# A change to a kernel

A Trainium2 kernel in raw Bass. Each change is traced through the code before it is run; then its result is given, and at the end why.

## The inputs

From the reference program:

~~~python
D_MODEL = 1024
BATCH = 1
SEQ = 512
DEPTH = 2
GRID_W = 64
CTX_LEN = 256
N_EVEN = (DEPTH + 1) // 2
N_ODD = DEPTH // 2
N_MOD = 6
ATT_WIDTH = D_MODEL // 2
HY_WIDTH = D_MODEL - ATT_WIDTH
ATT_V_DIM = 128
ATT_HEADS = ATT_WIDTH // ATT_V_DIM
ATT_QK_DIM = ATT_V_DIM // 2
Q_COLS = ATT_HEADS * 2 * ATT_QK_DIM
K_COLS = ATT_HEADS * 2 * ATT_QK_DIM
V_COLS = ATT_HEADS * ATT_V_DIM
KV_START = Q_COLS
HY_START = Q_COLS + K_COLS + V_COLS
HY_COLS = 3 * HY_WIDTH
IN_COLS = HY_START + HY_COLS
Q_BLOCK = 128
ROPE_BASE = 10000.0
HY_POS_EMB = 33
HY_FILTER_HIDDEN = 64
HY_SHORT_CONV = 3
HY_DECAY_TARGET = 1e-2
HY_FAST_DECAY_PCT = 0.3
HY_SLOW_DECAY_PCT = 1.5
HY_FILTER_STD = 0.005
POOL_WINDOWS = (2, 4, 8, 16)
POOL_GROUPS = len(POOL_WINDOWS)
POOL_GROUP_DIM = D_MODEL // POOL_GROUPS
D_FF = 4 * D_MODEL
NORM_EPS = 1e-6
SUBLN_EPS = 1e-5
LRU_WIDTH = D_MODEL
LRU_BLOCKS = 8
LRU_BLOCK_W = LRU_WIDTH // LRU_BLOCKS
CONV_W = 4
LRU_C = 8.0
MLA_HEADS = 8
QK_NOPE = 128
QK_ROPE = 64
def setup_inputs(seed=0):
    out = dict(first_inputs(seed))
    for name, value in second_inputs(seed + 1).items():
        if name != "x":
            out[name + "_2"] = value
    return out
def setup_inputs(seed=0):
    import zlib
    import numpy as np
    out = dict(_drawn_inputs(seed))
    spreads = {}
    factors = {'norm1_g': 3.292,
     'mix_b_out': 6.543,
     'lam_q1': 7.462,
     'lam_k1': 3.005,
     'lam_q2': 8.0,
     'lam_k2': 6.724,
     'subln_g': 5.003,
     'hy_conv_b': 8.0,
     'hy_pos_b1': 8.0,
     'hy_freq1': 8.0,
     'hy_pos_b2': 7.807,
     'hy_freq2': 8.0,
     'pool_scale': 4.847,
     'conv_b_2': 4.994,
     'lru_ba_2': 47.095,
     'lru_bx_2': 21.934,
     'q_norm_g_2': 8.0,
     'kv_norm_g_2': 8.0,
     'final_norm_g_2': 26.456}
    for name, (base, spread) in spreads.items():
        noise = np.random.default_rng([zlib.crc32(name.encode()), seed]).standard_normal(out[name].shape)
        drawn = base * np.exp(spread * noise) if base else spread * noise
        out[name] = jnp.asarray(drawn.astype(out[name].dtype))
    for name, factor in factors.items():
        out[name] = (out[name] * factor).astype(out[name].dtype)
    return out
~~~

## The kernel

This version passes the check below. Parts that the changes do not touch are left out, as marked.

~~~python
import math
import numpy as np
import concourse.bass as bass
from concourse import mybir
D, T, C = 1024, 512, 256
P = 128
KD = D // P
FF = 4 * D
F2 = -(-8 * D // (3 * 256)) * 256
SLOT = 2048
RING = 3
ADA_COLS = 384
# ... lines 13 to 18 left out
HEADS1, HEADS2 = 4, 8
# ... lines 20 to 53 left out
        self.index, self.name, self.slots, self.kt, self.mt = index, name, slots, kt, mt
# ... lines 55 to 58 left out
        self.ada = {}
# ... lines 60 to 63 left out
        st = Stage(i, *s)
        st.slot0, st.evac0, st.staged0, st.taken0 = slot, evac, staged, taken
# ... lines 66 to 71 left out
    for (i, s), count in zip(((0, 0), (0, 1), (1, 0), (1, 1), (2, 0), (2, 1)) + tuple((3, s) for s in range(5)),
                             (1, 1, 1, 1, 4, 4, 2, 2, 2, 1, 1)):
# ... lines 74 to 81 left out
        for st, s in section:
# ... lines 83 to 86 left out
        for (st, s), (after, t) in zip(section, section[1:]):
# ... lines 88 to 94 left out
        self.index, self.st, self.g0 = index, st, st.slot0
        self.buf, self.col = shift
        self.apart = apart
class Signal:
    def __init__(self, nc, ctx, name, step=1):
        self.sem = ctx.enter_context(nc.semaphore(name))
        self.step, self.raised, self.seen = step, 0, {}
    def next(self, me, n=1):
        self.seen[me.name] = self.seen.get(me.name, 0) + n
        return self.seen[me.name] * self.step
class Engine:
    def __init__(self, nc, ctx, name):
        self.name, self.e, self.last = name, None, None
        self.done = Signal(nc, ctx, f"{name}_done")
    def count(self, ins, sig):
        sig.raised += 1
        self.last = (sig, sig.raised)
        return ins
    def own(self):
        sig, n = self.last
        return sig.sem, n * sig.step
def build(nc, a, out):
# ... lines 117 to 121 left out
    with ctx:
        base0 = (nc.sbuf_base + 31) // 32 * 32
        total = (nc.sbuf_bytes_remaining - 64) // 4
        ctx.enter_context(nc.sbuf_tensor("slab", [P, total], f32))
        cursor = [base0]
        def place(name, shape, dt=f32, at=None):
            size = 4 * int(np.prod(shape[1:]))
            where = cursor[0] if at is None else at
            if at is None:
                cursor[0] += (size + 31) // 32 * 32
                assert cursor[0] <= base0 + 4 * total, (name, cursor[0])
            return nc.alloc_sbuf_tensor_at(name, list(shape), dt, offset=where)
        h = place("residual", [P, KD, T])
# ... lines 135 to 140 stand in the diff
        xl = place("x_lo", [P, KD, T], f32r, at=xz_at)
# ... lines 142 to 148 stand in the diff
        big = place("big", [P, 32, T])
        ada_at = cursor[0]
        ada_w = place("ada_w", [P, 2, 4 * ADA_COLS])
        extra = place("extra", [P, 6, T], at=ada_at)
        staging = place("staging", [P, 2, T])
        rstd = place("rstd", [P, T])
        sq = place("squares", [P, 2, T])
        t1 = place("t1", [P, T])
        ones = place("ones", [P, P])
        ident = place("ident", [P, P])
# ... lines 159 to 172 left out
        warm = place("warm", [P, 1])
# ... lines 174 to 180 left out
        lamp, eps6, eps5, lame, neglam, postg = (cols[:, 0:2], cols[:, 2:3], cols[:, 3:4], cols[:, 4:6],
                                                 cols[:, 6:7], cols[:, 7:8])
        fb = cols[:, 8:10]
# ... lines 184 to 186 left out
        ps = ctx.enter_context(nc.psum_tensor("psum", [P, 8, T], f32))
        def B(i, n=T):
            return ps[:, i, 0:n]
        def V(name, j=0, n=1, p=P):
            return vec[0:p, VEC[name][0] + j:VEC[name][0] + j + n]
        signals = {}
        def S(name, step=1):
            if name not in signals:
                signals[name] = Signal(nc, ctx, name, step)
            return signals[name]
        def L(name):
            return S(name, 16)
        w_loaded = [L("w_loaded%d" % r) for r in range(RING)]
        w_hi_ready, w_split = S("w_hi_ready"), S("w_split")
        slots = [(st, s) for st in stages for s in range(st.slots)]
# ... lines 202 to 206 left out
        slot_done = S("slot_done")
        evacuated = S("evacuated")
        staging_used = S("staging_used")
        x_ready = S("x_ready")
        ada_loaded = [L("ada_loaded0"), L("ada_loaded1")]
        first_rows = first_home[:, :, :]
        first_loaded = [L("first_loaded%d" % b) for b in range(ADA_DEEP)]
        first_w = big[:, 4:28, :].rearrange("p a t -> p (a t)").rearrange("p (b h n) -> p b h n", b=ADA_DEEP, h=2)
# ... lines 215 to 221 stand in the diff
            (hybrid[0][0], (0, 0), False), (hybrid[0][5], (0, 24), True),
            (hybrid[1][0], (1, 0), False), (hybrid[1][5], (1, 24), True)))]
        site_of = {x.g0: x for x in sites}
        merged = sites[2]
# ... lines 226 to 244 left out
        w_q = extra[:, 4:6, :].rearrange("p a t -> p (a t)")[:, 0:768].rearrange("p (k n) -> p k n", k=2)
        w_k, w_v = extra[:, 5, 256:512], shift_acc[:, :]
        ahead = {2: (0, 1), 3: (2, 3), 4: (4, 5), 5: (6, 7), 6: (8,)}
        LRU_W = small[:, 0:4, :].rearrange("p a t -> p (a t)").rearrange("p (g n) -> p g n", g=16)
        steps1 = [(hd, q) for hd in range(HEADS1) for q in range(T // P)]
        def rows1(n):
# ... lines 251 to 256 stand in the diff
        def _(eng):
            me = engines["sync"]
            me.e = eng
            def load(dst, src, sig):
                me.count(eng.dma_start(dst, src).then_inc(L(sig).sem, 16), L(sig))
            def load_first_ada(n):
# ... lines 263 to 265 left out
                for half in range(2):
                    eng.dma_start(first_w[:, b, half, :], a["ada0"][2 * n + half]).then_inc(first_loaded[b].sem, 16)
            def load_ada(layer, c, n, half):
                if n:
                    eng.wait_ge(ada_read.sem, 2 * n + half - 1)
                eng.dma_start(ada_w[:, half, :], a["ada%d" % layer][2 * c + half]).then_inc(ada_loaded[half].sem, 16)
            def load_slot(st, s):
                g = st.slot0 + s
                if g >= RING:
                    eng.wait_ge(slot_done.sem, g - RING + 1)
                eng.dma_start(raw[:, g % RING, 0:st.floats], a["w%d" % st.index][s]).then_inc(w_loaded[g % RING].sem, 16)
                if g >= 2:
                    before, b = slots[g - 2]
                    for layer, c, n, half in before.ada.get(b, []):
                        load_ada(layer, c, n, half)
            def load_stage(st, first=0):
                for s in range(first, st.slots):
                    load_slot(st, s)
            load(vec[:], a["vec"], "vec_loaded")
            load_first_ada(0)
            for half in range(2):
                k4 = slice(4 * half, 4 * half + 4)
                load(h[:, k4, :], a["xT"].rearrange("(k p) t -> p k t", p=P)[:, k4, :], "x_loaded%d" % half)
# ... lines 289 to 295 left out
            load_slot(mixed[0], 1)
            load(big[:, 28:30, :], a["rope1"].rearrange("b p t -> p b t"), "rope1_loaded")
            load(big[:, 30, :], a["v_bias"], "vbias_loaded")
            load_slot(mixed[1], 0)
# ... lines 300 to 320 stand in the diff
            load_slot(mlp1[0], 3)
            load(small[:, 4, :].bitcast(i32), a["pos2"], "pos2_loaded")
            for st in mlp1:
                load_stage(st, 4 if st is mlp1[0] else 0)
            load_slot(mlp2[0], 0)
            load_slot(mlp2[0], 1)
            eng.wait_ge(slot_done.sem, stages[9].slot0)
# ... lines 328 to 354 left out
            eng.wait_ge(L("stored").sem, 16 * (KD))
        @block.tensor
        def _(eng):
            me = engines["tensor"]
            me.e = eng
            mm = nc.tensor.matmul
# ... lines 361 to 406 left out
            def ada_column(n):
                for j in range(3):
                    at = 3 * (n % 2) + j
# ... lines 410 to 412 left out
            def first_ada(n):
                eng.wait_ge(first_loaded[n % ADA_DEEP].sem, 32 * (n // ADA_DEEP + 1))
                for kk in range(KD):
                    q, at = 32 * (kk % 4), kk % 4 * ADA_COLS
# ... lines 417 to 419 left out
            def turn(n):
# ... lines 421 to 458 left out
            def first_sum_of(n):
                eng.wait_ge(S("sq_summed").sem, 1 if n == T else 2)
                mm(B(6 if n == T else 7, n), ones[:], first_norms[n][0], start=True, stop=True).then_inc(S("first_summed").sem, 1)
            eng.wait_ge(S("consts_ready").sem, S("consts_ready").next(me))
            me.count(mm(ps[:, 6, 0:2], ones[0:64, :], lamp[0:64, :], start=True, stop=True).then_inc(S("lam_sums").sem, 1), S("lam_sums"))
# ... lines 464 to 472 left out
            me.count(turn(CTX_ADA_N - 1).then_inc(S("ada_turned").sem, 1), S("ada_turned"))
# ... lines 474 to 477 left out
            def scores1(n):
                hd, q = steps1[n]
                for c in range(2):
                    eng.wait_ge(S("exp1").sem, max(0, 2 * (n - 1) + c + 1))
# ... lines 482 to 486 left out
            eng.wait_ge(L("ident_loaded").sem, L("ident_loaded").next(me))
            def values1(hd):
                eng.wait_ge(S("turned1").sem, 4 * hd + 4)
                eng.wait_ge(S("head1").sem, hd)
                for j in range(KEYS1 // P):
                    ins = mm(B(6), big[:, 10 + j, hd * P:(hd + 1) * P], small[:, j, :], start=j == 0, stop=j == 5)
# ... lines 493 to 505 stand in the diff
                eng.wait_ge(S("turned1").sem, max(0, n))
                for j in range(KEYS1 // P):
# ... lines 508 to 553 stand in the diff
            eng.wait_ge(L("pool_loaded").sem, L("pool_loaded").next(me, 2))
            for n in range(KD):
                g, m = n // 2, n % 2
                eng.wait_ge(S("pooled").sem, 2 * g + 2)
                eng.wait_ge(S("pool_used").sem, max(0, n - 1))
                for k in range(2):
                    at = (2 * g + k) * 256 + m * P
# ... lines 561 to 564 left out
            for l in range(2):
                products(hybrid[l][0], xh, xl)
                eng.wait_ge(L("lru_loaded").sem, L("lru_loaded").next(me))
                gates = [(st, s) for st in hybrid[l][1:4] for s in range(st.slots)]
                for n, (st, s) in enumerate(gates):
                    if n < KD:
                        t, bank = n, 4 + 2 * (n % 2)
# ... lines 572 to 575 left out
                        mm(B(bank + 1), LRU_W[:, 8 + t, :], big[:, t, :], start=True, stop=True).then_inc(S("gates_out").sem, 1)
                    if n == KD:
# ... lines 578 to 580 left out
                        mm(B(5), ones[:], latent2, start=True, stop=True).then_inc(S("latents_summed").sem, 1)
# ... lines 582 to 584 left out
                def proj2(pair, o):
                    if o == 0:
                        eng.wait_ge(L("proj_loaded").sem, L("proj_loaded").next(me, 3))
# ... lines 588 to 647 left out
        def _(eng):
# ... lines 649 to 671 left out
            def tile_part(m, site=None):
                before = sum_added.seen.get("scalar", 0)
                if site is merged:
# ... lines 675 to 677 left out
                    act(sq[:, 1, :] if m else t1[:], h[:, m, :], ACT.Square,
                        scale=V("final_g", m)).then_inc(part_squared.sem, 1)
# ... lines 680 to 687 left out
            def root(site=None):
                eng.wait_ge(S("root_used").sem, S("root_ready").raised)
                eng.wait_ge(S("ssq_ready").sem, S("ssq_ready").next(me))
                me.count(act(rstd[:], B(6), ACT.Sqrt, bias=eps12[:] if site is merged else eps6,
                             scale=1.0 / D).then_inc(S("root_ready").sem, 1), S("root_ready"))
# ... lines 693 to 709 left out
            def split_hi(g):
                st = slots[g][0]
                r = g % RING
                eng.wait_ge(w_loaded[r].sem, 16 * (g // RING + 1))
                act(wh[:, r, 0:st.floats], raw[:, r, 0:st.floats], ACT.Copy).then_inc(w_hi_ready.sem, 1)
# ... lines 715 to 735 left out
            def angle_sine(st, s):
                if st is mlp1[1] and s in (2, 4):
                    eng.wait_ge(S("angles2").sem, S("angles2").next(me))
                    at = small[:, 5 if s == 2 else 6, :]
# ... lines 740 to 782 left out
            me.count(act(lame, ps[:, 6, 0:2], ACT.Exp).then_inc(S("lam_exp").sem, 1), S("lam_exp"))
# ... lines 784 to 800 left out
            stage(mixed[1], lambda s, o, r, dst: act(
                dst[:, 0:T if o < 2 else C], B(2 * r + o) if o < 2 else B(4 + 2 * r + o - 2, C), ident_f,
                bias=V("mix_b_in", 4 + 2 * s + o % 2)))
# ... lines 804 to 806 left out
            def exps1(n):
                for c in range(2):
# ... lines 809 to 815 left out
                    me.count(act(dst, ps[:, 2 * c:2 * c + 2, :].rearrange("p a t -> p (a t)")[:, 0:KEYS1],
                                         ACT.Exp, bias=negmax[:, 2 * (n % 2) + c:2 * (n % 2) + c + 1], scale=64 ** -0.5,
                                         accum_out=sums[:, 2 * (n % 2) + c:2 * (n % 2) + c + 1]).then_inc(S("exp1").sem, 1), S("exp1"))
                    eng.wait_ge(*me.own())
            def osq1(hd):
# ... lines 821 to 835 stand in the diff
                me.count(act(small[:, 0:6, q * P:(q + 1) * P],
                                        ps[:, 4:6, :].rearrange("p a t -> p (a t)")[:, 0:KEYS1].rearrange("p (j t) -> p j t", t=P),
                                        ACT.Copy).then_inc(S("turned1").sem, 1), S("turned1"))
                eng.wait_ge(*me.own())
# ... lines 840 to 873 stand in the diff
                evacuate(mixed[4], s, lambda s, o, r, dst: act(dst, B(2 * r + o), ident_f, bias=bias_out[:, 2 * s + o:2 * s + o + 1]))
                for m in (2 * s, 2 * s + 1):
                    eng.wait_ge(staging_used.sem, mixed[4].staged0 + m + 1)
# ... lines 877 to 885 left out
            for l in range(2):
                scaled_his(sites[2 + 2 * l])
                stage(hybrid[l][0], lru_in)
                def lru_gates(t):
                    n, bank = KD * l + t, 4 + 2 * (t % 2)
# ... lines 891 to 894 left out
                    if t == 1:
                        eng.wait_ge(staging_used.sem, hybrid[l][0].staged0 + KD)
                    me.count(act(tanh_of[t % 2], B(bank), ACT.Sigmoid, bias=V("ba%d" % l, t)).then_inc(me.done.sem, 1), me.done)
                    act(big[:, 29 + t % 2, :], B(bank + 1), ACT.Sigmoid, bias=V("bx%d" % l, t)).then_inc(S("gates_read").sem, 1)
                    eng.wait_ge(*me.own())
                    act(tanh_of[t % 2], tanh_of[t % 2], ACT.Tanh, scale=decay4[:, n:n + 1]).then_inc(S("tanh_ready").sem, 1)
                def lru_root(t):
                    eng.wait_ge(S("m2_ready").sem, KD * l + t + 1)
                    act(extra[:, 1 + t % 2, :], extra[:, 1 + t % 2, :], ACT.Sqrt, scale=-1.0).then_inc(S("m_ready").sem, 1)
# ... lines 904 to 908 left out
                def latent_roots():
                    eng.wait_ge(S("latents_summed").sem, l + 1)
                    eng.wait_ge(S("root_used").sem, S("root_ready").raised)
                    act(rstd[:], B(4), ACT.Sqrt, bias=eps6, scale=0.5 / P)
                    act(latent2, B(5), ACT.Sqrt, bias=eps6, scale=1.0 / P).then_inc(S("latent_roots").sem, 1)
# ... lines 914 to 973 left out
        def _(eng):
# ... lines 975 to 978 left out
                eng.wait_ge(S("root_ready").sem, S("root_ready").next(me))
# ... lines 980 to 1080 left out
            def reduce_angle(dst, x, turn, scratch, p=P):
                me.count(v.tensor_scalar(scratch, x, 1.0 / (2 * math.pi), float(turn), ALU.mult, ALU.add).then_inc(me.done.sem, 1), me.done)
                eng.wait_ge(*me.own())
                me.count(v.tensor_scalar(scratch, scratch, ROUND, None, ALU.add).then_inc(me.done.sem, 1), me.done)
                eng.wait_ge(*me.own())
                me.count(v.tensor_scalar(scratch, scratch, ROUND, None, ALU.subtract).then_inc(me.done.sem, 1), me.done)
                eng.wait_ge(*me.own())
                me.count(v.scalar_tensor_tensor(dst, scratch, -TWO_PI_HI, x, ALU.mult, ALU.add).then_inc(me.done.sem, 1), me.done)
                eng.wait_ge(*me.own())
                me.count(v.scalar_tensor_tensor(dst, scratch, -TWO_PI_MID, dst, ALU.mult, ALU.add).then_inc(me.done.sem, 1), me.done)
                eng.wait_ge(*me.own())
                me.count(v.scalar_tensor_tensor(dst, scratch, -TWO_PI_LO, dst, ALU.mult, ALU.add).then_inc(me.done.sem, 1), me.done)
                eng.wait_ge(*me.own())
                if turn:
                    me.count(v.tensor_scalar(dst, dst, turn * 2 * math.pi, None, ALU.add).then_inc(me.done.sem, 1), me.done)
                    eng.wait_ge(*me.own())
                return v.tensor_scalar(dst, dst, SIN_MAX, -SIN_MAX, ALU.min, ALU.max)
            def split_lo(g):
                st = slots[g][0]
                r, n = g % RING, st.floats
                eng.wait_ge(w_hi_ready.sem, g + 1)
                v.tensor_tensor(wl[:, r, 0:n], raw[:, r, 0:n], wh[:, r, 0:n].bitcast(f32), ALU.subtract).then_inc(w_split.sem, 1)
# ... lines 1103 to 1120 left out
            def ada_products(layer, n, half):
                c = sc2[:, :, 0] if layer < 2 else V("c_2", 0, 8)
                eng.wait_ge(ada_loaded[half].sem, 16 * (n + 1))
                for k in range(4):
                    w = ada_w[:, half, k * ADA_COLS:(k + 1) * ADA_COLS]
                    kk, to = 4 * half + k, acc_of(n)
# ... lines 1127 to 1138 left out
            def ada_store(layer, c, n):
                at = 3 * (n % 2)
# ... lines 1141 to 1358 left out
            def max1(n):
                for c in range(2):
                    at = 2 * (n % 2) + c
                    eng.wait_ge(S("scores1").sem, S("scores1").next(me))
                    me.count(v.reduce_max(rowmax[:, at:at + 1], ps[:, 2 * c:2 * c + 2, :].rearrange("p a t -> p (a t)")[:, 0:KEYS1], AX).then_inc(me.done.sem, 1), me.done)
                    eng.wait_ge(*me.own())
                    me.count(v.tensor_scalar(negmax[:, at:at + 1], rowmax[:, at:at + 1], -(64 ** -0.5), None, ALU.mult).then_inc(S("negmax1").sem, 1), S("negmax1"))
                    eng.wait_ge(*me.own())
            def combine1(n):
                at = 2 * (n % 2)
                eng.wait_ge(S("exp1").sem, S("exp1").next(me, 2))
                me.count(v.reciprocal(rsum[:, at:at + 2], sums[:, at:at + 2]).then_inc(me.done.sem, 1), me.done)
                eng.wait_ge(*me.own())
                me.count(v.tensor_tensor(rsum[:, at + 1:at + 2], rsum[:, at + 1:at + 2], neglam, ALU.mult).then_inc(me.done.sem, 1), me.done)
                eng.wait_ge(*me.own())
                me.count(v.tensor_scalar(rows1(n), rows1(n), rsum[:, at:at + 1], None, ALU.mult).then_inc(me.done.sem, 1), me.done)
# ... lines 1375 to 1378 left out
            def head1(hd):
                inverse_root()
                me.count(v.tensor_tensor(t1[:], B(6), rstd[:], ALU.mult).then_inc(me.done.sem, 1), me.done)
                eng.wait_ge(*me.own())
                me.count(v.tensor_scalar(t1[:], t1[:], postg, None, ALU.mult).then_inc(S("root_used").sem, 1), S("root_used"))
                eng.wait_ge(*me.own())
                me.count(v.tensor_copy(xh[:, hd, :], t1[:]).then_inc(S("head1").sem, 1), S("head1"))
# ... lines 1386 to 1447 stand in the diff
                split(xh[:, 4 + j, :], xl[:, 4 + j, :], t1[:])
            eng.wait_ge(ada_stored.sem, LATE_N)
            gains(gain[:, :], mods[:, 0, 32:40], V("norm2_g0", 0, 8))
            add_out(mixed[4], (0, 16), sites[0])
# ... lines 1452 to 1462 left out
            eng.wait_ge(L("pool_loaded").sem, L("pool_loaded").next(me, 2))
            Z = PAD
            for k in range(KD):
                g = k // 2
                row = pads[:, 0, :]
                me.count(v.scalar_tensor_tensor(row[:, Z:Z + T], h[:, k, :], gain[:, k:k + 1], rstd[:], ALU.mult, ALU.mult).then_inc(me.done.sem, 1), me.done)
# ... lines 1469 to 1471 left out
                cur, nxt, half = row, 1, 0
# ... lines 1473 to 1644 left out
def layouts(i):
# ... lines 1646 to 1662 left out
    freq = (p % 64) // 32 * 16 + p % 16
# ... lines 1664 to 1682 left out
        for half in range(2):
# ... lines 1684 to 1686 left out
    for n in range(2):
        w = i["w_in_2"][n]
        kr = w[:, 1408:1472][:, order]
# ... lines 1690 to 1692 left out
        for half in range(2):
            ws += [both[:, half * F2:(half + 1) * F2], i["w_ffn_out_2"][n][half * F2 // 2:(half + 1) * F2 // 2]]
    for n, (w, (name, slots, kt, mt)) in enumerate(zip(ws, _STAGES)):
# ... lines 1696 to 1728 left out
        .reshape(2, P, 384) for q in range(4)]) for n in range(2)]))
# ... lines 1730 to 1745 left out
~~~

## The check

Each version is built for the chip and then run in the instruction-level simulator with its race detector on. The run must end, and the outputs must be finite and agree with the reference within bounds. A version can fail by a data race, a semaphore race, a deadlock, NaN or inf, wrong values, a read of memory that it has not written, or a refusal by the build. The simulator fills memory that was never written with NaN and refuses most reads of bytes that still belong to an earlier tile.

## Change 1, to the kernel above

~~~diff
--- before.py
+++ after.py
@@ -135,6 +135,7 @@
         first_at = cursor[0]
         first_home = place("first_rows", [P, CTX_ADA_N, ADA_COLS])
         xh = place("x_hi", [P, KD, T], f32r, at=first_at)
+        taps_sum = place("taps_sum", [P, 4, T], at=first_at + 4 * 4 * T)
         cursor[0] = first_at + 4 * KD * T
         xz_at = cursor[0]
         xz = place("x_mod", [P, KD, T])
@@ -142,7 +143,9 @@
         raw_at = cursor[0]
         raw = place("w_raw", [P, RING, SLOT])
         wl = place("w_lo", [P, RING, SLOT], f32r, at=raw_at)
+        wh_at = cursor[0]
         wh = place("w_hi", [P, RING, SLOT], f32r)
+        ring_f = place("ring_f32", [P, RING, 4, T], at=wh_at)
         small_at = cursor[0]
         small = place("small", [P, 8, T])
         big_at = cursor[0]
@@ -215,7 +218,7 @@
         ada_used, acc_ready, ada_cols = S("ada_used"), S("acc_ready"), S("ada_cols")
         ada_read, ada_stored = S("ada_read"), S("ada_stored")
         mixed, mlp1, mlp2 = stages[0:5], stages[5:9], stages[9:13]
-        apart = (0, 1)
+        apart = (0, 1, mixed[4].slot0, mixed[4].slot0 + 1)
         hybrid = [stages[13:22], stages[22:31]]
         sites = [Site(n, *x) for n, x in enumerate((
             (mlp1[0], (0, 24), True), (mlp2[0], (1, 24), False),
@@ -251,6 +254,35 @@
             e = big[:, 24:27, :] if n % 2 == 0 else extra[:, 0:3, :]
             return e.rearrange("p a t -> p (a t)")[:, 0:KEYS1]
         other1 = extra[:, 3:6, :].rearrange("p a t -> p (a t)")[:, 0:KEYS1]
+        ring_in = [raw[:, r, :].rearrange("p (a t) -> p a t", a=4) for r in range(RING)]
+        decay, dft_sin, dft_cos = ring_in
+        u_cols, u_spec = ring_f[:, 0], (ring_f[:, 1], ring_f[:, 2])
+        taps_diff = xz[:, 4:8, :]
+        sin_back = taps_diff
+        hidden1, hidden2 = big[0:64, 27, :], big[0:64, 31, :]
+        filter_w = staging[0:64, :, :]
+        k_spec = ([small[:, 6, :], small[:, 7, :], staging[:, 0, :], staging[:, 1, :]], [big[:, 27 + f, :] for f in range(4)])
+        K_ORDER = ((11, 1, 0, 0), (12, 0, 1, 0), (13, 0, 0, 1), (13, 1, 1, 1), (14, 0, 0, 2), (14, 1, 1, 2),
+                   (15, 0, 0, 3), (15, 1, 1, 3))
+        fill_at = {}
+        def fill_of(n):
+            a = {0: ("angle", 0), 1: ("turn", 1), 2: ("angle", 1)}.get(n)
+            b = {0: ("turn", 0), 1: ("turn", 2), 2: ("turn", 3), 12: ("last",)}.get(n)
+            if 4 <= n < 12:
+                a = ("tap", (n - 4) // 2, (n - 4) % 2)
+            if 3 <= n < 11:
+                b = ("u", (n - 3) // 4, (n - 3) % 4)
+            for m, late, part, f in K_ORDER:
+                if m == n and late:
+                    b = ("k", part, f)
+                elif m == n:
+                    a = ("k", part, f)
+            return a, b
+        for n, (hd, q) in enumerate(steps1):
+            for name in (fill_of(n)[0], ("osum", hd - 1) if hd and q == 1 else None, fill_of(n)[1]):
+                if name:
+                    fill_at[name] = len(fill_at) + 1
+        fill_at["osum", HEADS1 - 1] = len(fill_at) + 1
         pads = small[:, 0:4, :].rearrange("p a t -> p (a t)")[:, 0:3 * (T + 2 * PAD)].rearrange("p (b n) -> p b n", b=3)
         block = ctx.enter_context(nc.Block())
         @block.sync
@@ -300,21 +332,27 @@
             load(ident[:], a["ident"], "ident_loaded")
             load(causal[:], a["causal"], "causal_loaded")
             load_stage(mixed[1], 1)
-            for st in mixed[2:4]:
-                load_stage(st)
-            load_slot(mixed[4], 0)
-            load_slot(mixed[4], 1)
-            eng.wait_ge(S("head1").sem, HEADS1)
-            load(big[:, 0:4, :], a["dft_cos"].rearrange("(k p) t -> p k t", p=P), "dft_loaded")
-            load(big[:, 4:8, :], a["dft_sin"].rearrange("(k p) t -> p k t", p=P), "dft_loaded")
+            load_stage(mixed[2])
+            hy, out1 = mixed[3], mixed[4]
+            load_stage(hy)
             load(small[0:33, 6, 0:64], a["pos_w1"], "filter_loaded")
-            load(extra[0:33, 0, :], a["pos_z"], "filter_loaded")
+            load(small[0:33, 7, :], a["pos_z"], "filter_loaded")
             load(small[0:64, 6, 64:128], a["pos_w2"], "filter_loaded")
-            load(small[0:64, 4:6, :], a["pos_w3"].rearrange("p (a n) -> p a n", a=2), "filter_loaded")
-            load(small[:, 0:4, :], a["decay"].rearrange("(k p) t -> p k t", p=P), "filter_loaded")
-            eng.wait_ge(S("taps").sem, 4)
-            load(small[:, 4:8, :], a["dft_sin_back"].rearrange("(k p) t -> p k t", p=P), "dft_back_loaded")
-            load_stage(mixed[4], 2)
+            eng.wait_ge(slot_done.sem, hy.slot0 + 4)
+            load(decay, a["decay"].rearrange("(k p) t -> p k t", p=P), "decay_loaded")
+            eng.wait_ge(slot_done.sem, hy.slot0 + 5)
+            load(dft_sin, a["dft_sin"].rearrange("(k p) t -> p k t", p=P), "dft_loaded")
+            eng.wait_ge(slot_done.sem, hy.slot0 + 6)
+            load(dft_cos, a["dft_cos"].rearrange("(k p) t -> p k t", p=P), "dft_loaded")
+            eng.wait_ge(staging_used.sem, out1.staged0)
+            load(filter_w, a["pos_w3"].rearrange("p (a n) -> p a n", a=2), "filter_w_loaded")
+            eng.wait_ge(S("taps_used").sem, 4)
+            load_slot(out1, 0)
+            eng.wait_ge(S("fill_out").sem, fill_at["k", 1, 3])
+            load(sin_back, a["dft_sin_back"].rearrange("(k p) t -> p k t", p=P), "dft_back_loaded")
+            load_slot(out1, 1)
+            eng.wait_ge(S("conv_out").sem, 4)
+            load_stage(out1, 2)
             load_slot(mlp1[0], 0)
             load_slot(mlp1[0], 1)
             load_slot(mlp1[0], 2)
@@ -493,13 +531,81 @@
                 me.count(ins.then_inc(S("values1").sem, 1), S("values1"))
             def osum1():
                 eng.wait_ge(S("osq1").sem, S("osq1").next(me))
-                me.count(mm(B(7), ones[:], sq[:, 0, :], start=True, stop=True).then_inc(S("osum1").sem, 1), S("osum1"))
+                fill_free()
+                filled(mm(B(7), ones[:], sq[:, 0, :], start=True, stop=True))
+            def fill_free():
+                eng.wait_ge(S("fill_read").sem, S("fill_out").raised)
+            def filled(ins):
+                me.count(ins.then_inc(S("fill_out").sem, 1), S("fill_out"))
+            def turn_u(j):
+                fill_free()
+                for t in range(4):
+                    ins = nc.tensor.transpose(ps[:, 7, t * P:(t + 1) * P], big[:, 20 + j, t * P:(t + 1) * P], ident[:])
+                filled(ins)
+            def filter_layer(n):
+                fill_free()
+                if n == 0:
+                    eng.wait_ge(L("filter_loaded").sem, L("filter_loaded").next(me, 3))
+                    filled(mm(ps[0:64, 7, :], small[0:33, 6, 0:64], small[0:33, 7, :], start=True, stop=True))
+                else:
+                    eng.wait_ge(S("sines").sem, 1)
+                    filled(mm(ps[0:64, 7, :], small[0:64, 6, 64:128], hidden1, start=True, stop=True))
+            def taps(t, half):
+                fill_free()
+                if t == 0 and half == 0:
+                    eng.wait_ge(L("filter_w_loaded").sem, L("filter_w_loaded").next(me))
+                    eng.wait_ge(S("sines").sem, 2)
+                filled(mm(B(7), hidden2[:, t * P:(t + 1) * P], filter_w[:, half, :], start=True, stop=True))
+            def spectrum(of, part, f):
+                fill_free()
+                if of == "u":
+                    eng.wait_ge(S("u_turned").sem, 4)
+                    if part == 0 and f == 0:
+                        eng.wait_ge(L("dft_loaded").sem, L("dft_loaded").next(me, 2))
+                    src = u_cols
+                else:
+                    eng.wait_ge(S("taps_used").sem, 4)
+                    src = taps_diff if part else taps_sum
+                table = dft_sin if part else dft_cos
+                for t in range(4):
+                    ins = mm(B(7), table[:, t, f * P:(f + 1) * P], src[:, t, :], start=t == 0, stop=t == 3)
+                filled(ins)
+            def last_term():
+                fill_free()
+                for t in range(4):
+                    ins = mm(ps[0:1, 7, :], dft_sin[:, t, 0:1], taps_sum[:, t, :], start=t == 0, stop=t == 3)
+                filled(ins)
+            def fill(use):
+                if use is None:
+                    return
+                if use[0] == "turn":
+                    turn_u(use[1])
+                elif use[0] == "angle":
+                    filter_layer(use[1])
+                elif use[0] == "tap":
+                    taps(use[1], use[2])
+                elif use[0] == "last":
+                    last_term()
+                else:
+                    spectrum(*use)
+            def back(f):
+                eng.wait_ge(S("product_ready").sem, f + 1)
+                if f == 0:
+                    eng.wait_ge(L("dft_back_loaded").sem, L("dft_back_loaded").next(me))
+                    eng.wait_ge(S("exp1").sem, 2 * len(steps1))
+                    eng.wait_ge(S("turned1").sem, len(steps1))
+                for j in range(4):
+                    mm(B(2 + j), big[:, f, j * P:(j + 1) * P], dft_cos[:, f, :], start=f == 0, stop=False)
+                    ins = mm(B(2 + j), big[:, 4 + f, j * P:(j + 1) * P], sin_back[:, f, :], start=False, stop=f == 3)
+                    if f == 3:
+                        me.count(ins.then_inc(S("conv_out").sem, 1), S("conv_out"))
             scores1(0)
             for n, (hd, q) in enumerate(steps1):
                 if n + 1 < len(steps1):
                     scores1(n + 1)
                 if hd and q == 0:
                     values1(hd - 1)
+                fill(fill_of(n)[0])
                 if hd and q == 1:
                     osum1()
                 eng.wait_ge(S("weights1").sem, S("weights1").next(me))
@@ -508,46 +614,12 @@
                     ins = nc.tensor.transpose(ps[:, 4 + j // 4, (j % 4) * P:(j % 4 + 1) * P],
                                               rows1(n)[:, j * P:(j + 1) * P], ident[:])
                 me.count(ins.then_inc(S("turns1").sem, 1), S("turns1"))
+                fill(fill_of(n)[1])
             values1(HEADS1 - 1)
+            back(0)
             osum1()
-            eng.wait_ge(L("filter_loaded").sem, L("filter_loaded").next(me, 5))
-            eng.wait_ge(S("head1").sem, HEADS1)
-            me.count(mm(ps[0:64, 0, :], small[0:33, 6, 0:64], extra[0:33, 0, :], start=True, stop=True).then_inc(S("pos_out").sem, 1), S("pos_out"))
-            eng.wait_ge(S("sines").sem, S("sines").next(me))
-            me.count(mm(ps[0:64, 1, :], small[0:64, 6, 64:128], extra[0:64, 1, :], start=True, stop=True).then_inc(S("pos_out").sem, 1), S("pos_out"))
-            eng.wait_ge(S("sines").sem, S("sines").next(me))
-            for t in range(4):
-                eng.wait_ge(S("taps_used").sem, max(0, t - 1))
-                for half in range(2):
-                    ins = mm(B(2 + 2 * (t % 2) + half), extra[0:64, 2, t * P:(t + 1) * P], small[0:64, 4 + half, :],
-                             start=True, stop=True)
-                me.count(ins.then_inc(S("taps").sem, 1), S("taps"))
-            for j in range(4):
-                eng.wait_ge(S("u_turned").sem, max(0, j - 1))
-                for t in range(4):
-                    ins = nc.tensor.transpose(ps[:, 6 + j % 2, t * P:(t + 1) * P], big[:, 20 + j, t * P:(t + 1) * P], ident[:])
-                me.count(ins.then_inc(S("u_turns").sem, 1), S("u_turns"))
-            eng.wait_ge(L("dft_loaded").sem, L("dft_loaded").next(me, 2))
-            eng.wait_ge(S("taps_used").sem, 4)
-            eng.wait_ge(S("u_turned").sem, 4)
-            for t in range(4):
-                ins = mm(ps[0:1, 6, :], big[:, 4 + t, 0:1], big[:, 8 + t, :], start=t == 0, stop=t == 3)
-            me.count(ins.then_inc(S("nyquist").sem, 1), S("nyquist"))
-            for n in range(16):
-                which, part, f = n // 8, n // 4 % 2, n % 4
-                eng.wait_ge(S("spectrum_out").sem, max(0, n - 3))
-                for t in range(4):
-                    src = small[:, t, :] if which else big[:, 8 + 4 * part + t, :]
-                    ins = mm(B(n % 4), big[:, 4 * part + t, f * P:(f + 1) * P], src, start=t == 0, stop=t == 3)
-                me.count(ins.then_inc(S("spectrum").sem, 1), S("spectrum"))
-            eng.wait_ge(L("dft_back_loaded").sem, L("dft_back_loaded").next(me))
-            for f in range(4):
-                eng.wait_ge(S("product_ready").sem, S("product_ready").next(me))
-                for j in range(4):
-                    mm(B(4 + j), big[:, 8 + f, j * P:(j + 1) * P], big[:, f, :], start=f == 0, stop=False)
-                    ins = mm(B(4 + j), big[:, 12 + f, j * P:(j + 1) * P], small[:, 4 + f, :], start=False, stop=f == 3)
-                    if f == 3:
-                        me.count(ins.then_inc(S("conv_out").sem, 1), S("conv_out"))
+            for f in range(1, 4):
+                back(f)
             products(mixed[4], xh, xl)
             mlp(mlp1)
             row_sums()
@@ -821,15 +893,42 @@
                 eng.wait_ge(S("values1").sem, hd + 1)
                 me.count(act(sq[:, 0, :], B(6), ACT.Square).then_inc(S("osq1").sem, 1), S("osq1"))
                 eng.wait_ge(*me.own())
-            def oroot1():
-                eng.wait_ge(S("osum1").sem, S("osum1").next(me))
+            def oroot1(hd):
+                eng.wait_ge(S("fill_out").sem, fill_at["osum", hd])
                 eng.wait_ge(S("root_used").sem, S("root_ready").raised)
-                me.count(act(rstd[:], B(7), ACT.Sqrt, bias=eps5, scale=1.0 / P).then_inc(S("root_ready").sem, 1), S("root_ready"))
-                eng.wait_ge(*me.own())
+                me.count(act(rstd[:], B(7), ACT.Sqrt, bias=eps5, scale=1.0 / P).then_inc(S("fill_read").sem, 1), S("fill_read"))
+                eng.wait_ge(S("fill_read").sem, fill_at["osum", hd])
+                me.count(act(warm[:], eps5, ACT.Copy).then_inc(S("root_ready").sem, 1), S("root_ready"))
+                eng.wait_ge(*me.own())
+            def fill(use):
+                if use is None or use[0] in ("angle", "tap"):
+                    return
+                eng.wait_ge(S("fill_out").sem, fill_at[use])
+                if use[0] == "turn":
+                    j = use[1]
+                    act(u_cols[:, :, j * P:(j + 1) * P], B(7).rearrange("p (t n) -> p t n", n=P), ACT.Copy).then_inc(S("fill_read").sem, 1)
+                    eng.wait_ge(S("fill_read").sem, fill_at[use])
+                    me.count(act(warm[:], eps5, ACT.Copy).then_inc(S("u_turned").sem, 1), S("u_turned"))
+                elif use[0] == "last":
+                    act(k_spec[1][0][0:1, :], ps[0:1, 7, :], ACT.Copy, scale=V("dft_scale", p=1)).then_inc(S("fill_read").sem, 1)
+                else:
+                    of, part, f = use
+                    if of == "u":
+                        ins = act(u_spec[part][:, f, :], B(7), ACT.Copy)
+                    elif f == 0:
+                        ins = act(k_spec[part][f], B(7), ACT.Copy, scale=V("dft_scale"))
+                    else:
+                        ins = act(k_spec[part][f], B(7), ACT.Copy, scale=1.0 / T)
+                    ins.then_inc(S("fill_read").sem, 1)
+                    eng.wait_ge(S("fill_read").sem, fill_at[use])
+            def sine(n):
+                eng.wait_ge(S("angles").sem, n + 1)
+                act((hidden1, hidden2)[n], ring_f[0:64, 2, 1, :], ACT.Sin).then_inc(S("sines").sem, 1)
             exps1(0)
             for n, (hd, q) in enumerate(steps1):
                 if n + 1 < len(steps1):
                     exps1(n + 1)
+                fill(fill_of(n)[0])
                 eng.wait_ge(S("turns1").sem, n + 1)
                 if q == 0:
                     eng.wait_ge(S("values1").sem, max(0, hd))
@@ -840,34 +939,15 @@
                 if hd and q == 0:
                     osq1(hd - 1)
                 if hd and q == 1:
-                    oroot1()
+                    oroot1(hd - 1)
+                fill(fill_of(n)[1])
+                if n in (0, 2):
+                    sine(n // 2)
             osq1(HEADS1 - 1)
-            oroot1()
-            for n in range(2):
-                eng.wait_ge(S("angles").sem, S("angles").next(me))
-                me.count(act(extra[0:64, 1 + n, :], extra[0:64, 3, :], ACT.Sin).then_inc(S("sines").sem, 1), S("sines"))
-                eng.wait_ge(*me.own())
-            eng.wait_ge(S("taps_used").sem, 4)
-            for j in range(4):
-                eng.wait_ge(S("u_turns").sem, S("u_turns").next(me))
-                me.count(act(small[:, 0:4, j * P:(j + 1) * P],
-                                         B(6 + j % 2).rearrange("p (t n) -> p t n", n=P), ACT.Copy).then_inc(S("u_turned").sem, 1), S("u_turned"))
-                eng.wait_ge(*me.own())
-            eng.wait_ge(S("nyquist").sem, S("nyquist").next(me))
-            me.count(act(sq[0:1, 0, :], ps[0:1, 6, :], ACT.Copy, scale=V("dft_scale", p=1)).then_inc(S("nyquist_read").sem, 1), S("nyquist_read"))
-            eng.wait_ge(*me.own())
-            for n in range(16):
-                which, part, f = n // 8, n // 4 % 2, n % 4
-                eng.wait_ge(S("spectrum").sem, S("spectrum").next(me))
-                dst = big[:, (8 if which else 24) + 4 * part + f, :]
-                if which:
-                    ins = act(dst, B(n % 4), ACT.Copy)
-                elif f == 0:
-                    ins = act(dst, B(n % 4), ACT.Copy, scale=V("dft_scale"))
-                else:
-                    ins = act(dst, B(n % 4), ACT.Copy, scale=1.0 / T)
-                me.count(ins.then_inc(S("spectrum_out").sem, 1), S("spectrum_out"))
-                eng.wait_ge(*me.own())
+            split_hi(mixed[4].slot0)
+            oroot1(HEADS1 - 1)
+            eng.wait_ge(S("product_ready").sem, 4)
+            split_hi(mixed[4].slot0 + 1)
             bias_out = V("mix_b_out", 0, 8)
             ready_root()
             for s in range(mixed[4].slots):
@@ -1386,62 +1466,67 @@
                 eng.wait_ge(*me.own())
                 me.count(v.tensor_tensor(xl[:, hd, :], t1[:], xh[:, hd, :].bitcast(f32), ALU.subtract).then_inc(x_ready.sem, 1), x_ready)
                 eng.wait_ge(*me.own())
+            def filter_angle(n):
+                eng.wait_ge(S("fill_out").sem, fill_at["angle", n])
+                x, angle, turns = (ring_f[0:64, 2, r, :] for r in range(3))
+                v.tensor_scalar(x, ps[0:64, 7, :], V("freq%d" % (n + 1), p=64), fb[0:64, n:n + 1],
+                                ALU.mult, ALU.add).then_inc(S("fill_read").sem, 1)
+                eng.wait_ge(S("fill_read").sem, fill_at["angle", n])
+                me.count(reduce_angle(angle, x, 0, turns).then_inc(S("angles").sem, 1), S("angles"))
+                eng.wait_ge(*me.own())
+            def tap_rows(t, half):
+                eng.wait_ge(S("fill_out").sem, fill_at["tap", t, half])
+                if t == 0 and half == 0:
+                    eng.wait_ge(L("decay_loaded").sem, L("decay_loaded").next(me))
+                to = t1[:] if half else sq[:, 1, :]
+                v.tensor_tensor(to, B(7), decay[:, t, :], ALU.mult).then_inc(S("fill_read").sem, 1)
+                eng.wait_ge(S("fill_read").sem, fill_at["tap", t, half])
+                if half:
+                    if t == 0:
+                        me.count(v.memset(t1[0:1, :], 0.0).then_inc(me.done.sem, 1), me.done)
+                        eng.wait_ge(*me.own())
+                    me.count(v.tensor_tensor(taps_sum[:, t, :], sq[:, 1, :], t1[:], ALU.add).then_inc(me.done.sem, 1), me.done)
+                    me.count(v.tensor_tensor(taps_diff[:, t, :], sq[:, 1, :], t1[:], ALU.subtract).then_inc(S("taps_used").sem, 1), S("taps_used"))
+                    eng.wait_ge(*me.own())
+            def product(f):
+                eng.wait_ge(S("fill_read").sem, fill_at[("k", 1, f) if f else ("last",)])
+                ur, us, kr, ks = u_spec[0][:, f, :], u_spec[1][:, f, :], k_spec[0][f], k_spec[1][f]
+                pr, pi = big[:, f, :], big[:, 4 + f, :]
+                me.count(v.tensor_tensor(t1[:], us, ks, ALU.mult).then_inc(me.done.sem, 1), me.done)
+                me.count(v.tensor_tensor(sq[:, 1, :], us, kr, ALU.mult).then_inc(me.done.sem, 1), me.done)
+                me.count(v.tensor_tensor(pi, ur, ks, ALU.mult).then_inc(me.done.sem, 1), me.done)
+                me.count(v.tensor_tensor(pr, ur, kr, ALU.mult).then_inc(me.done.sem, 1), me.done)
+                eng.wait_ge(*me.own())
+                me.count(v.tensor_tensor(pi, pi, sq[:, 1, :], ALU.add).then_inc(me.done.sem, 1), me.done)
+                eng.wait_ge(*me.own())
+                if f == 0:
+                    me.count(v.tensor_copy(pi[0:1], t1[0:1, :]).then_inc(me.done.sem, 1), me.done)
+                    eng.wait_ge(*me.own())
+                    me.count(v.memset(t1[0:1, :], 0.0).then_inc(me.done.sem, 1), me.done)
+                    eng.wait_ge(*me.own())
+                me.count(v.tensor_tensor(pr, pr, t1[:], ALU.subtract).then_inc(S("product_ready").sem, 1), S("product_ready"))
+                eng.wait_ge(*me.own())
             max1(0)
             for n, (hd, q) in enumerate(steps1):
                 combine1(n)
                 if n + 1 < len(steps1):
                     max1(n + 1)
+                if n in (0, 2):
+                    filter_angle(n // 2)
+                if 4 <= n < 12:
+                    tap_rows((n - 4) // 2, (n - 4) % 2)
                 if hd and q == 2:
                     head1(hd - 1)
+            product(0)
+            product(1)
             head1(HEADS1 - 1)
-            for n in range(2):
-                eng.wait_ge(S("pos_out").sem, S("pos_out").next(me))
-                me.count(v.tensor_scalar(extra[0:64, 4, :], ps[0:64, n, :], V("freq%d" % (n + 1), p=64), fb[0:64, n:n + 1],
-                                        ALU.mult, ALU.add).then_inc(me.done.sem, 1), me.done)
-                eng.wait_ge(*me.own())
-                me.count(reduce_angle(extra[0:64, 3, :], extra[0:64, 4, :], 0, extra[0:64, 5, :]).then_inc(S("angles").sem, 1), S("angles"))
-                eng.wait_ge(*me.own())
-            eng.wait_ge(L("filter_loaded").sem, L("filter_loaded").next(me, 5))
-            for t in range(4):
-                eng.wait_ge(S("taps").sem, S("taps").next(me))
-                bank = 2 + 2 * (t % 2)
-                me.count(v.tensor_tensor(t1[:], B(bank), small[:, t, :], ALU.mult).then_inc(me.done.sem, 1), me.done)
-                eng.wait_ge(*me.own())
-                me.count(v.tensor_tensor(sq[:, 1, :], B(bank + 1), small[:, t, :], ALU.mult).then_inc(me.done.sem, 1), me.done)
-                eng.wait_ge(*me.own())
-                if t == 0:
-                    me.count(v.memset(sq[0:1, 1, :], 0.0).then_inc(me.done.sem, 1), me.done)
-                    eng.wait_ge(*me.own())
-                me.count(v.tensor_tensor(big[:, 8 + t, :], t1[:], sq[:, 1, :], ALU.add).then_inc(me.done.sem, 1), me.done)
-                eng.wait_ge(*me.own())
-                me.count(v.tensor_tensor(big[:, 12 + t, :], t1[:], sq[:, 1, :], ALU.subtract).then_inc(S("taps_used").sem, 1), S("taps_used"))
-                eng.wait_ge(*me.own())
-            eng.wait_ge(S("nyquist_read").sem, S("nyquist_read").next(me))
-            eng.wait_ge(S("spectrum_out").sem, S("spectrum_out").next(me, 16))
-            me.count(v.tensor_copy(big[0:1, 28, :], sq[0:1, 0, :]).then_inc(me.done.sem, 1), me.done)
-            eng.wait_ge(*me.own())
-            for f in range(4):
-                ur, us, kr, ks = big[:, 8 + f, :], big[:, 12 + f, :], big[:, 24 + f, :], big[:, 28 + f, :]
-                me.count(v.tensor_tensor(t1[:], us, ks, ALU.mult).then_inc(me.done.sem, 1), me.done)
-                eng.wait_ge(*me.own())
-                me.count(v.tensor_tensor(sq[:, 1, :], us, kr, ALU.mult).then_inc(me.done.sem, 1), me.done)
-                eng.wait_ge(*me.own())
-                me.count(v.tensor_tensor(us, ur, ks, ALU.mult).then_inc(me.done.sem, 1), me.done)
-                eng.wait_ge(*me.own())
-                me.count(v.tensor_tensor(us, us, sq[:, 1, :], ALU.add).then_inc(me.done.sem, 1), me.done)
-                eng.wait_ge(*me.own())
-                me.count(v.tensor_tensor(ur, ur, kr, ALU.mult).then_inc(me.done.sem, 1), me.done)
-                eng.wait_ge(*me.own())
-                if f == 0:
-                    me.count(v.tensor_copy(us[0:1], t1[0:1, :]).then_inc(me.done.sem, 1), me.done)
-                    eng.wait_ge(*me.own())
-                    me.count(v.memset(t1[0:1, :], 0.0).then_inc(me.done.sem, 1), me.done)
-                    eng.wait_ge(*me.own())
-                me.count(v.tensor_tensor(ur, ur, t1[:], ALU.subtract).then_inc(S("product_ready").sem, 1), S("product_ready"))
-                eng.wait_ge(*me.own())
+            product(2)
+            product(3)
+            split_lo(mixed[4].slot0)
+            split_lo(mixed[4].slot0 + 1)
             for j in range(4):
                 eng.wait_ge(S("conv_out").sem, S("conv_out").next(me))
-                me.count(v.scalar_tensor_tensor(t1[:], big[:, 20 + j, :], V("hy_bias", j), B(4 + j), ALU.mult, ALU.add).then_inc(me.done.sem, 1), me.done)
+                me.count(v.scalar_tensor_tensor(t1[:], big[:, 20 + j, :], V("hy_bias", j), B(2 + j), ALU.mult, ALU.add).then_inc(me.done.sem, 1), me.done)
                 eng.wait_ge(*me.own())
                 me.count(v.tensor_tensor(t1[:], t1[:], big[:, 16 + j, :], ALU.mult).then_inc(me.done.sem, 1), me.done)
                 eng.wait_ge(*me.own())
~~~

### Trace

1. Hunks in order.
- Layout: `taps_sum` aliases the upper half of `xh`; `ring_f` aliases `wh`.
- `apart` gains the first two slots of `mixed[4]`.
- Views: `ring_in` over `raw` gives `decay`, `dft_sin`, `dft_cos`; also `u_cols`, `u_spec`, `taps_diff`, `hidden1/2`, `filter_w`, `k_spec`; then `fill_of` and `fill_at`.
- Sync: `load_slot(out1, 0)` now follows `taps_used >= 4`, slot 1 follows `fill_out`, and slots 2 on follow `conv_out >= 4`.
- Tensor: fills on bank 7 with `fill_out`/`fill_read`; `back(f)` on banks 2 to 5.
- Scalar: `fill`, `sine`, `oroot1(hd)`, two explicit `split_hi`.
- Vector: `filter_angle`, `tap_rows`, `product`, two explicit `split_lo`; the convolution is read from `B(2 + j)`.

2. Does fill numbering match issue order? `fill_at` numbers, for each n, `fill_of(n)[0]`, then osum of hd-1 when q is 1, then `fill_of(n)[1]`. Tensor issues `fill(fill_of(n)[0])`, `osum1()`, `fill(fill_of(n)[1])`.
- n=0: angle 0 = 1, turn 0 = 2.
- n=1: turn 1 = 3, turn 2 = 4. n=2: angle 1, turn 3 = 5, 6.
- n=5: tap(0,1), osum 0, u(0,2).
- n=11: tap(3,1), then k(0,0). n=12: k(1,0), then last. n=15: k(0,3), k(1,3).
- The final osum comes after the loop on both sides.

The numbers agree.

3. Can two engines' increments of `fill_read` be confused? `fill_free` waits for `fill_read >= fill_out.raised` before each fill, so only one fill is outstanding. Its single reader waits for `fill_out` at that number and adds one. The values are strictly serial, which closes the semaphore question.

4. Bank 2 to 5 reuse: `back(0)` waits `exp1 >= 32` and `turned1 >= 16`, so the score banks 2, 3 and the transpose banks 4, 5 have been read. Later, `products(mixed[4])` may write banks 2, 3 while Vector still reads `B(2 + j)`. Its bank choice and `x_ready` waits are in left-out lines, so this stays open.

5. Buffers. `product(0)` writes `big` 0 and 4 after `combine1(15)`, hence after the last scores. Values sit in `big` 10 to 15, outside rows 0 to 7. `k_spec[1]` covers `big` 27 to 30; `hidden1` (27) is last read at fill angle 1, and `hidden2` is row 31. `filter_w` in `staging` is last read at n=11, and `k_spec[0][2]` overwrites it at n=14. No clash there.

6. Ring slots. The stage/slot pairs in the `zip` name two slots each for stages 0, 1 and 2, and 0 to 4 of stage 3. The hyena input has 1536 columns, which is 6 slots of 256 columns (8*256 = 2048 floats). So `hy.slot0` = 6 and `out1.slot0` = 12. Decay goes in raw 0 after `slot_done >= 10` (slot 9 was the last user), dft_sin in raw 1 after 11, dft_cos in raw 2 after 12. `out1` slot 0 (g=12) reuses raw 0 after `taps_used >= 4`. As ring storage this is ordered.

7. But `load_slot` does more than load a slot: `if g >= 2: before, b = slots[g - 2]` then `for layer, c, n, half in before.ada.get(b, []): load_ada(...)`. For g=12, `slots[10]` is stage 3, slot 4. Does that slot carry ada work? The `zip` pairs `(3, 4)` with the last count, 1. The counts sum to 1+1+1+1+4+4+2+2+2+1+1 = 20. Layer 0 has 6*1024/384 = 16 column blocks. The context part, 2048 columns, takes 6 of them, if `CTX_ADA_N` is 6, leaving 10 blocks, or 20 halves. The sum matches, so the half at (3, 4) is the last late half. The loop body is left out, but the arithmetic supports this reading.

8. Where was it issued before? `load_slot(mixed[4], 0)` stood directly after hy's loads and waited only for `slot_done >= 12-3+1 = 10`. The ada half therefore arrived while hy slot 4 was being worked on. After the change the same `load_ada` sits behind `eng.wait_ge(S("taps_used").sem, 4)` on the sync queue.

9. Who consumes it, and when? `ada_products` on Vector waits `ada_loaded[half].sem >= 16 * (n + 1)`. Could the consumption come after the taps? `ada_w` is 2*1536 floats per partition, 12288 bytes, and `extra` is 6*512 floats, 12288 bytes at the same `ada_at`. Attention writes the `extra` rows: the odd-step exponentials go to 0:3 and `other1` is 3:6, in use from n=0. In the passing kernel the ada halves must therefore be read before the attention steps start. Vector thus performs the last `ada_products` ahead of `max1(0)`, in the hyena section.

10. The cycle follows. Vector stops before attention at `ada_loaded` for the last half. That DMA is behind `taps_used >= 4`. `taps_used` is raised only in `tap_rows(t, 1)`, at steps n = 5, 7, 9, 11, later in the same Vector stream. Tensor cannot help, because its scores and weights depend on Vector's `negmax1` and `weights1`. Sync may stall even sooner, at the `staging_used` wait, with the same result. Nothing else issues that half: the printed new sync lines contain no separate `load_ada`, and the hunk does not touch the count table.

11. Could the consumption instead be later, avoiding the cycle? Then the late DMA would overwrite `extra` while steps n >= 11 use it as `other1`, a data race. The passing kernel's early load would also have been overwritten by attention before its use. The early-consumption reading is the consistent one.

12. Remaining places. Scalar's `split_hi(slot0 + 1)` waits `product_ready >= 4`. Vector reaches product(3) after `head1(3)`, which needs `oroot1`, issued earlier on Scalar. `back(0)` needs `product_ready >= 1` and dft_back, both reachable before `head1(3)`. No second cycle appears.

13. Weighing: the moved `load_slot(out1, 0)` carries the last late ada half behind a semaphore that Vector can raise only after consuming that half. This is met on every schedule, before attention begins and before the possible bank overlap of step 4. The residual doubt is the left-out body that fills `ada`. The forecast is a hang.

Verdict before the run: it deadlocks (chance of passing: 12 in 100).

### Result

The version deadlocked.

~~~text
DeadlockException: Deadlock detected!
simulate(): machine quiescent with 26 timeline(s) still parked — deadlock:
  core 0 I-12344: parked on SemWait { wait: SyncWait { sync_type: semaphore, id: 203, ant_name: Some("negmax1"), wait_mode: sem_ge_imm, wait_value: Some(1), wait_reg: None }, receive_overhead_ns: 4 }
  core 0 I-15322: parked on SemWait { wait: SyncWait { sync_type: semaphore, id: 112, ant_name: Some("ada_loaded1"), wait_mode: sem_ge_imm, wait_value: Some(160), wait_reg: None }, receive_overhead_ns: 7 }
  core 0 I-1819: parked on SemWait { wait: SyncWait { sync_type: semaphore, id: 118, ant_name: Some("acc_ready"), wait_mode: sem_ge_imm, wait_value: Some(10), wait_reg: None }, receive_overhead_ns: 29 }
[cut]
~~~

## Trying a fix

Steps 7 to 10 found this. Vector's `ada_loaded1` wait of 160 is 16 * (9 + 1), the tenth late block's second half; `acc_ready` at 10, likely Tensor's, and Scalar's `negmax1` at 1 follow. The message is cut. That half needs issuing right after `hy.slot0 + 4`, and only once.

~~~diff
--- before.py
+++ after.py
@@ -307,5 +307,5 @@
                     eng.wait_ge(slot_done.sem, g - RING + 1)
                 eng.dma_start(raw[:, g % RING, 0:st.floats], a["w%d" % st.index][s]).then_inc(w_loaded[g % RING].sem, 16)
-                if g >= 2:
+                if g >= 2 and g != mixed[4].slot0:
                     before, b = slots[g - 2]
                     for layer, c, n, half in before.ada.get(b, []):
@@ -340,4 +340,6 @@
             load(small[0:64, 6, 64:128], a["pos_w2"], "filter_loaded")
             eng.wait_ge(slot_done.sem, hy.slot0 + 4)
+            for layer, c, n, half in hy.ada.get(4, []):
+                load_ada(layer, c, n, half)
             load(decay, a["decay"].rearrange("(k p) t -> p k t", p=P), "decay_loaded")
             eng.wait_ge(slot_done.sem, hy.slot0 + 5)
~~~

The half again follows `slot_done >= 10`, the count before the change, and `load_ada` keeps its `ada_read` wait, so Vector can reach attention and later raise `taps_used`. The guard stops a second issue at slot 12; slot 13 follows `hy` slot 5, which the `zip` leaves empty. The main risk is a hidden second fault: the loads into `small` rows 6 and 7, early use of bank 7, or left-out splitting around `apart`. The odds are somewhat better than even. Chance of passing: 66 in 100.

The patched version passed the check.

The run confirms that issuing the half ahead of the new waits that follow `slot_done` >= 10 ends the deadlock; the patched version was not run on a chip. The patch cures the fault and gives up no printed part of the change. The cause's "needs issuing right after `hy.slot0 + 4`" is too narrow: the order requires it ahead of the first wait whose increment depends on that half. That is the `taps_used` wait at the latest, or the `staging_used` wait before it if Vector takes a later hyena slot's staged tiles only after that half; the printed lines do not settle which. Calling the parked `acc_ready` wait Tensor's guesses at left-out lines. The guard alone was not tested.

## Why change 1 failed

The rule is that a wait must not stand ahead of work that its own increment depends on. It comes from the kernel's semaphores: `taps_used` rises in `tap_rows`, later in Vector's stream than the late ada products. Before the change, `load_slot(mixed[4], 0)` came directly after the hyena loads. It needed `slot_done` >= 10 and, in `load_ada`, `ada_read` >= 2 * 9 + 1 - 1 = 18, which Vector's earlier halves likely raise. The semaphores form the cycle, so a chip would hang too; the Trainium skill's page on debugging hangs lists unsatisfiable waits as a cause.

The trace in hindsight. The forecast was right. Steps 7 to 10 decided it. Step 8 is incomplete: it gives `slot_done` >= 10 as the only wait, but `load_ada` also waits for `ada_read`, here at 18; this does not change the forecast. Step 6 inferred the slot counts, and step 7 assumed a `CTX_ADA_N` of 6 with the filling body left out. The patched version issues `hy.ada.get(4, [])` early and skips the one carry at `mixed[4].slot0`, and it passed, which agrees with both. Step 9 placed the consumption by inference, and Vector parked with `negmax1` still below 1 supports it. The bank doubt of step 4 was not reached in the failing run; the patch leaves those lines alone, and the patched version passed the simulator.

To carry over. When a load call is moved behind a new wait, list every DMA its helper also issues, and check that no consumer of those stands before the increment that the new wait needs.
